# A change to a kernel

A Trainium2 kernel in raw Bass. Each change is traced through the code before it is run; then its result is given, and at the end why.

## The inputs

From the reference program:

~~~python
D_MODEL = 2048
BATCH = 1
SEQ = 256
DEPTH = 1
N_MIXERS = 3
EPS = 1e-6
SB_HEADS = 16
SB_HEAD_DIM = D_MODEL // SB_HEADS
SB_WIDTH = SB_HEADS * SB_HEAD_DIM
Q_BLOCK = 128
GM_CHUNK = 128
GM_GROUPS = 16
GM_WIDTH = D_MODEL
GM_GROUP_DIM = GM_WIDTH // GM_GROUPS
SSD_INNER = 2 * D_MODEL
SSD_HEAD_DIM = 64
SSD_HEADS = SSD_INNER // SSD_HEAD_DIM
SSD_GROUPS = 8
SSD_HPG = SSD_HEADS // SSD_GROUPS
SSD_STATE = 128
SSD_CONV = 4
SSD_CHUNK = 128
SSD_CONV_DIM = SSD_INNER + 2 * SSD_GROUPS * SSD_STATE
SSD_PROJ = SSD_INNER + SSD_CONV_DIM + SSD_HEADS
MLP_HIDDEN = 4 * D_MODEL
N_A = len(range(0, DEPTH, N_MIXERS))
N_B = len(range(1, DEPTH, N_MIXERS))
N_C = len(range(2, DEPTH, N_MIXERS))
HEAD_DIM = 64
NSA_HEADS = 16
NSA_KV_HEADS = 2
NSA_HPG = NSA_HEADS // NSA_KV_HEADS
CMP_LEN = 32
CMP_STRIDE = 16
CMP_HIDDEN = 128
SLC_BLOCK = 64
N_SELECT = 16
NSA_WINDOW = 512
FORCE_BONUS = 1e4
SWA_HEADS = 16
SWA_KV_HEADS = 2
SWA_HPG = SWA_HEADS // SWA_KV_HEADS
SWA_WINDOW = 128
def setup_inputs(seed=0):
    out = dict(first_inputs(seed))
    for name, value in second_inputs(seed + 1).items():
        if name != "x":
            out[name + "_2"] = value
    return out
def setup_inputs(seed=0):
    import zlib
    import numpy as np
    out = dict(_drawn_inputs(seed))
    spreads = {}
    factors = {'norm_mix_g': 3.796,
     'norm_mlp_g': 3.281,
     'sb_q_norm_g': 8.0,
     'sb_k_norm_g': 8.0,
     'attn_norm_2': 8.0,
     'cmp_pos_k_2': 8.0,
     'cmp_pos_v_2': 27.356,
     'sinks_2': 64.0,
     'ffn_norm_2': 64.0,
     'final_norm_2': 7.81}
    for name, (base, spread) in spreads.items():
        noise = np.random.default_rng([zlib.crc32(name.encode()), seed]).standard_normal(out[name].shape)
        drawn = base * np.exp(spread * noise) if base else spread * noise
        out[name] = jnp.asarray(drawn.astype(out[name].dtype))
    for name, factor in factors.items():
        out[name] = (out[name] * factor).astype(out[name].dtype)
    return out
~~~

## The kernel

This version passes the check below. Parts that the changes do not touch are left out, as marked.

~~~python
from contextlib import ExitStack
import concourse.bass as bass
import numpy as np
from concourse import mybir
F32 = mybir.dt.float32
F32R = mybir.dt.float32r
U32 = mybir.dt.uint32
ACT = mybir.ActivationFunctionType
ALU = mybir.AluOpType
AX = mybir.AxisListType
P = 128
SEQ = 256
TT = SEQ // P
D = 2048
# ... lines 15 to 18 left out
BANK = 512
# ... lines 20 to 26 left out
CMP_BLOCKS = 15
# ... lines 28 to 30 left out
PEER_HEADS = 8
NKEYS = 128
TOPK = 16
SLOTS = PEER_HEADS * TOPK
# ... lines 35 to 38 left out
C_IDENT, C_FLIP, C_STICK, C_TRI, C_ONES, C_IOTA, C_BLOCK = 0, 128, 256, 384, 512, 640, 656
# ... lines 40 to 71 left out
        self.sem, self.value, self.events, self.known = sem, 0, {}, None
    def tick(self, event):
        assert event not in self.events, event
        self.value += 1
        self.events[event] = self.value
        return self.sem, 1
    def at(self, event):
        return self.sem, self.known[event] if self.known else 1
# ... lines 80 to 90 left out
    def wait_ge(self, sem, value):
        if self.met.get(sem.num, 0) < value:
            self.met[sem.num] = value
            self.e.wait_ge(sem, value)
# ... lines 95 to 99 left out
NSPLIT = 3
NLOW = 2
RING = 3
UNITS = 8
UNIT = 2 * PANEL
# ... lines 105 to 119 left out
    at = 0
    for _, w, row0, n, col0, width in panels:
# ... lines 122 to 125 left out
def weight_plan(panels):
    first, cuts, pieces, sizes, places = {}, {}, {}, [], []
    for t in range(TT):
        at = 0
        for name, _, _, n, _, width in panels:
# ... lines 131 to 138 left out
def build(nc, ins, out, panels_of):
    with ExitStack() as ctx:
        def sb(name, shape, dt=F32):
            return ctx.enter_context(nc.sbuf_tensor(name, shape, dt))
        def sem(name):
            return ctx.enter_context(nc.semaphore(name))
        signals = []
        def signal(name):
            signals.append(Signal(sem(name)))
            return signals[-1]
        with ExitStack() as first_pass:
# ... lines 150 to 153 left out
            w_hi, w_lo = parts("w_hi", [P, NSPLIT, UNIT]), parts("w_lo", [P, NLOW, UNIT])
# ... lines 155 to 157 left out
        ring = sb("ring", [P, RING, UNIT])
        resid = sb("resid", [P, TT, D])
# ... lines 160 to 183 left out
        ps = [ctx.enter_context(nc.psum_tensor(f"ps{i}", [P, BANK], F32)) for i in range(8)]
# ... lines 185 to 192 left out
        def cst(at, n=P):
# ... lines 194 to 197 left out
        stick, tri, ones = cst(C_STICK), cst(C_TRI), cst(C_ONES)
# ... lines 199 to 229 left out
        e_buf, et_buf = region(2048, 2, BANK), region(3072, 2, BANK)
# ... lines 231 to 242 left out
        slot_f = region(8512, 3, HS)
        cand_of = [region(5120 + 1024 * h, HALF, TOPK * TOPK) for h in range(2)]
# ... lines 245 to 257 stand in the diff
        gain_in["final"] = sem("gain_final_in")
        const_in, qk_in, sink_in = sem("const_in"), sem("qk_gain_in"), sem("sink_in")
        onehot_in, table_in, bias_out = sem("onehot_in"), sem("table_in"), sem("bias_out")
        w1_in = sem("cmp_w1_in")
        pos_in, w2_in = sem("cmp_pos_in"), sem("cmp_w2_in")
        bias_in = [sem(f"bias{i}_in") for i in range(4)]
        subkeys_in = sem("subkeys_in")
        row_in = [sem(f"row{i}_in") for i in range(NROWS)]
        stored_out = [sem(f"stored_out{t}") for t in range(TT)]
        act_steps, dve_steps = sem("act_steps"), sem("dve_steps")
        hi_split, lo_split, unit_used = signal("hi_split"), signal("lo_split"), signal("unit_used")
# ... lines 269 to 279 left out
        cleared, pair_turned, pair_copied = signal("cleared"), signal("pair_turned"), signal("pair_copied")
        doubled, double_turned, double_taken = signal("doubled"), signal("double_turned"), signal("double_taken")
        pos_turned, pos_taken, flat_made = signal("pos_turned"), signal("pos_taken"), signal("flat_made")
        cmp_hidden, cmp_gelu, cmp_out, cmp_taken = (signal(n) for n in (
            "cmp_hidden", "cmp_gelu", "cmp_out", "cmp_taken"))
        gate_exp, gate_made, bias_turned, bias_back = (signal(n) for n in (
            "gate_exp", "gate_made", "bias_turned", "bias_back"))
        c_logits, c_shifted, c_exp, c_turned, c_taken = (signal(n) for n in (
            "c_logits", "c_shifted", "c_exp", "c_turned", "c_taken"))
        u_logits, u_maxed, u_negated, u_exp = (signal(n) for n in ("u_logits", "u_maxed", "u_negated", "u_exp"))
        u_turned, u_copied, u_valued, c_valued = (signal(n) for n in (
            "u_turned", "u_copied", "u_valued", "c_valued"))
        weighed, sink_sum, sink_exp, sink_done = (signal(n) for n in (
            "weighed", "sink_sum", "sink_exp", "sink_done"))
        mix_turned, mix_hi, mix_lo = signal("mix_turned"), signal("mix_hi"), signal("mix_lo")
        sub_turned, sub_taken = signal("sub_turned"), signal("sub_taken")
        qp_turned, qp_copied, score_made, score_copied = (signal(n) for n in (
            "qp_turned", "qp_copied", "score_made", "score_copied"))
        chosen, route_cut, route_exp = signal("chosen"), signal("route_cut"), signal("route_exp")
        dotted, gelu_made, added_row = signal("dotted"), signal("gelu_made"), signal("added_row")
        out_squared, out_made = signal("out_squared"), signal("out_made")
        RESIDUAL = ("wo", "out", "mix")
        def taken(t, name, j):
            return (taken_dve if name[0] in RESIDUAL else taken_act).at((t, name, j))
        def x_ready(stage, t, g):
            return (x_hi if t else x_lo).at((stage, t, g))
        HG = [BANK // P // (t + 1) for t in range(TT)]
        NG = [HEADS1 // HG[t] for t in range(TT)]
        def o_ready(t, g):
            return (o_hi if t else o_lo).at((t, g))
        def hid_ready(t, j, i):
# ... lines 311 to 313 left out
        UNIT_LIST = []
        for t in range(TT):
            per = 2 - t
            us = [("a", g, [(kind, h0 + i) for i in range(per) for kind in "sw"])
# ... lines 318 to 340 left out
            at = (KV_VS if kind == "s" else KV_VW) + h // HPG2 * HD2
            return kvg[kb][:, at:at + HD2]
# ... lines 343 to 348 stand in the diff
        def tensor(e):
            q = Seat(e)
            free = [None] * 8
            def wait_free(bank):
                if free[bank]:
                    q.wait_ge(*free[bank])
            def turn(bank, srcs):
                for i, src in enumerate(srcs):
                    made = e.transpose(ps[bank][:, i * P:(i + 1) * P], src, ident)
                return made
            def gemm(t, name, x, banks, wait_x, at_u=None, start=True, stop=True):
                bank_cuts = list(zip(banks, cuts[name]))
                for u in range(UNITS):
# ... lines 362 to 365 left out
                    if t == 0:
                        hi, lo = x
                        q.wait_ge(*hi_split.at(n))
                        for xs in (hi, lo):
                            for k, at in ks:
                                for bank, (c, m) in bank_cuts:
# ... lines 372 to 374 left out
                                    e.matmul(ps[bank][:, :m], xs[:, k, :], unit(w_hi, n)[:, at + c:at + c + m],
                                             start=begin, stop=False, **nochk)
                        q.wait_ge(*lo_split.at(n))
                        for k, at in ks:
                            for bank, (c, m) in bank_cuts:
# ... lines 380 to 392 stand in the diff
                        at_u(u)
                if stop:
                    for j, bank in enumerate(banks):
                        free[bank] = taken(t, name, j)
            def norm_group(stage, t, src, g):
# ... lines 398 to 400 left out
                turn(4 + g, [src[:, k * P:(k + 1) * P] for k in range(4 * g, 4 * g + 4)]).then_inc(
# ... lines 402 to 413 left out
            def bias_tables():
# ... lines 415 to 421 left out
                for t in range(TT):
                    wait_free(6 + t)
                    for c in range(CMP_BLOCKS):
                        col = C_OHC + OHC_BASE + t * P - CMP_STRIDE * c - (CMP_LEN - 1)
                        mm = e.matmul(ps[6 + t][:, c * HEADS2:(c + 1) * HEADS2], onehot_b[:, col:col + P],
                                      table[:, 0:HEADS2], start=True, stop=True)
                    mm.then_inc(*bias_made.tick(("cmp", t)))
# ... lines 429 to 439 left out
            def turn_queries(t, panel):
                for i in range(2):
                    for j in range(2):
                        q.wait_ge(*taken(t, ("wq", panel), j))
# ... lines 444 to 447 left out
            def score(t, panel):
                q.wait_ge(*sub_taken.at(0))
                for i in range(2):
                    q.wait_ge(*qp_copied.at((t, panel, i)))
                    wait_free(6 + i)
                    for k in range(4 * i, 4 * i + 4):
                        mm = e.matmul(ps[6 + i][:, k % 4 * P:(k % 4 + 1) * P], qp_t[:, k, :], sub_t[:, k % 2, :],
                                      start=True, stop=True, **nochk)
                    mm.then_inc(*score_made.tick((t, panel, i)))
# ... lines 457 to 464 left out
            def forward(t):
# ... lines 466 to 493 left out
                def stick_scores(g):
# ... lines 495 to 499 left out
                    for i in range(HG[t]):
                        h = g * HG[t] + i
                        for kb in range(t + 1):
                            c = i * width + kb * P
                            mm = e.matmul(z[:, c:c + P], k_t[kb][:, h, :], q_t[:, h, :], start=i == 0 and kb == 0, stop=False,
                                          **nochk)
                        mm = e.matmul(z[:, c:c + P], ident, stick, start=False, stop=True, **nochk)
                    mm.then_inc(*z_scored.tick((t, g)))
                def stick_sums(g):
                    z = ps[g % 4]
                    q.wait_ge(*softplus.at((t, g)))
                    for i in range(HG[t]):
                        c = i * width
                        for kb in range(t + 1):
                            mm = e.matmul(z[:, c + kb * P:c + (kb + 1) * P], tri, z_b[:, g % 2, c + kb * P:c + (kb + 1) * P],
                                          start=False, stop=kb == t, **nochk)
                        if t:
                            mm = e.matmul(z[:, c:c + P], ones, z_b[:, g % 2, c + P:c + 2 * P], start=False, stop=True, **nochk)
                    mm.then_inc(*z_summed.tick((t, g)))
                    free[g % 4] = stick_a.at((t, g))
                def stick_values(g):
# ... lines 521 to 527 left out
                    for i in range(HG[t]):
                        h = g * HG[t] + i
                        for kb in range(t + 1):
                            c = i * width + kb * P
                            mm = e.matmul(o[:, i * P:(i + 1) * P], v_tok[kb][:, h * P:(h + 1) * P], z_a[:, g % 2, c:c + P],
# ... lines 533 to 579 left out
                def turn_pairs(panel):
                    for i in range(2):
                        bank = 4 + i
                        for j in range(2):
                            q.wait_ge(*taken(t, ("q2", panel), j))
# ... lines 585 to 594 left out
                def compress_hidden(which):
# ... lines 596 to 598 left out
                    for k in range(DK):
                        mm = e.matmul(ps[6][:, :2 * CMP_BLOCKS], w1[:, which, k, :], flat[:, k, :],
                                      start=(k == 0), stop=(k == DK - 1))
                    mm.then_inc(*cmp_hidden.tick((t, which)))
# ... lines 603 to 628 left out
                def compressed_logits():
# ... lines 630 to 632 left out
                    for h in range(HEADS2):
                        mm = e.matmul(ps[6][:, h * CMP_BLOCKS:(h + 1) * CMP_BLOCKS], q2_t[:, h // 2, :],
                                      ckz[:, h // HPG2, h % 2, :CMP_BLOCKS], start=True, stop=True, **nochk)
                    mm.then_inc(*c_logits.tick(t))
                def compressed_turn():
                    n_cmp = HPG2 * CMP_BLOCKS
                    q.wait_ge(*c_exp.at(t))
                    for g in range(GROUPS2):
                        mm = e.transpose(ps[6][:n_cmp, g * P:(g + 1) * P], e_buf[:, 0, g * n_cmp:(g + 1) * n_cmp], ident)
                    mm.then_inc(*c_turned.tick(t))
# ... lines 643 to 672 left out
                us = UNIT_LIST[t]
                def unit_logits(n):
# ... lines 675 to 677 left out
                    q.wait_ge(*pair_copied.at((t, 1 if us[n][0] == "b" else 0, 1)))
                    for i, part in enumerate(us[n][2]):
                        for kb in range(t + 1):
                            c = i * width + kb * P
                            mm = e.matmul(ps[bank][:, c:c + P], part_query(part), part_keys(part, kb), start=True,
                                          stop=True, **nochk)
                    mm.then_inc(*u_logits.tick((t, n)))
                    free[bank] = u_maxed.at((t, n, len(us[n][2]) - 1))
                def unit_turn(n):
                    bank = 2 + n % 2
                    q.wait_ge(*u_exp.at((t, n, len(us[n][2]) - 1)))
                    wait_free(bank)
                    turn(bank, [e_buf[:, n % 2, j * P:(j + 1) * P] for j in range(4)]).then_inc(*u_turned.tick((t, n)))
                    free[bank] = u_copied.at((t, n))
                def unit_weigh(n):
                    q.wait_ge(*u_copied.at((t, n)))
                    g, i = divmod(n, PER_A[t])
                    if i == 0:
                        if g:
                            for j, bank in enumerate((6, 4, 5)):
                                free[bank] = weighed.at((t, g - 1, j))
                        wait_free(4)
                        wait_free(5)
                    for i, part in enumerate(us[n][2]):
                        bank, col = part_out(part)
                        for kb in range(t + 1):
                            c = i * width + kb * P
                            mm = e.matmul(ps[bank][:, col:col + HD2], et_buf[:, n % 2, c:c + P], part_values(part, kb),
                                          start=kb == 0, stop=kb == t, **nochk)
                    mm.then_inc(*u_valued.tick((t, n)))
# ... lines 708 to 756 left out
                gemm(t, ("wq", 0), xs, (0, 1), normed_x("n4", t), late_groups("n4", t, xn))
                gemm(t, ("wq", 1), xs, (2, 3), normed_x("n4", t), queries(t, 0))
# ... lines 759 to 761 left out
            score(1, 1)
        def scalar(e):
# ... lines 764 to 779 stand in the diff
                    free()
                for j, (bank, (c, m)) in enumerate(zip(banks, cuts[name])):
                    e.activation(dst[:, c:c + m], ps[bank][:, :m], func).then_inc(*taken_act.tick((t, name, j)))
            def square_bank(stage, t, dst, b):
                cols = slice(b * BANK, (b + 1) * BANK)
                e.activation(dst[:, cols], resid[:, t, cols], ACT.Square, accum_out=ss[:, b:b + 1]).then_inc(
                    *squared.tick((stage, t, b)))
            def root(event, dst, src, width):
                q.wait_ge(*mean_made.at(event))
                q.wait_ge(*started.at("eps"))
                e.activation(dst, src, ACT.Sqrt, scale=1.0 / width, bias=eps_col).then_inc(*rooted.tick(event))
            def norm_group(stage, t, g):
                q.wait_ge(*x_turned.at((stage, t, g)))
                dst = (act32 if t else act_hi)[:, 4 * g:4 * g + 4, :]
                e.activation(dst, ps[4 + g][:, :].rearrange("p (k q) -> p k q", k=4), ACT.Copy).then_inc(
# ... lines 795 to 800 left out
            def queries_in(t, panel):
                for i in range(2):
# ... lines 803 to 805 left out
                    e.activation(qp_t[:, 4 * i:4 * i + 4, :], ps[4 + i][:, :].rearrange("p (k q) -> p k q", k=4),
                                 ACT.Copy).then_inc(*qp_copied.tick((t, panel, i)))
            def scores_in(t, panel):
                for i in range(2):
                    r0 = panel * 8 + 4 * i
                    q.wait_ge(*score_made.at((t, panel, i)))
                    e.activation(scores[:, r0:r0 + 4, :], ps[6 + i][:, :].rearrange("p (k q) -> p k q", k=4),
                                 ACT.Copy).then_inc(*score_copied.tick((t, panel, i)))
# ... lines 814 to 820 left out
            def slot_weights(t):
                q.wait_ge(*dotted.at((t, SLOTS - 1)))
                q.wait_ge(*route_cut.at((t, 1)))
                e.activation(route[:, t, :], route[:, t, :], ACT.Exp).then_inc(*route_exp.tick(t))
                e.activation(hidden[:, t, :], hidden[:, t, :], ACT.Gelu_apprx_tanh).then_inc(*gelu_made.tick(t))
            def forward(t):
# ... lines 827 to 831 left out
                def heads(p):
                    dst, h0 = (q_t if p < 2 else k_t[t]), (p % 2) * 8
                    def at_u(u):
                        if u == 0:
                            for j in range(2):
                                q.wait_ge(*taken(t, ("qkv", p), j))
# ... lines 838 to 841 left out
                        if u == 6:
                            for i in range(2):
# ... lines 844 to 846 left out
                                if t and p == 2:
                                    q.wait_ge(*u_turned.at((0, len(UNIT_LIST[0]) - 1)))
# ... lines 849 to 860 left out
                for g in range(4 if t else 2):
                    if t:
                        q.wait_ge(*used(0, ("wq", 1)))
# ... lines 864 to 889 left out
                def stick_take(g):
                    dst = (act32 if t else act_hi)[:, g * HG[t]:(g + 1) * HG[t], :]
                    q.wait_ge(*stick_o.at((t, g)))
                    q.wait_ge(*used(t, ("qkv", 5)))
# ... lines 894 to 899 stand in the diff
                        stick_logs(g)
                    if 1 <= g <= NG[t]:
                        stick_weights(g - 1)
                def norm(stage, name, dst, free, both_panels=True):
                    for b in range(2 if both_panels else 0, 4):
                        q.wait_ge(*taken_dve.at((t, name, b % 2 if both_panels else b)))
                        free()
# ... lines 907 to 924 left out
                def hidden_in(j, i):
                    src = ps[4 + i][:, :].rearrange("p (k q) -> p k q", k=4)
# ... lines 927 to 929 left out
                    if t:
                        e.activation(hid32[:, 4 * i:4 * i + 4, :], src, ACT.Square).then_inc(*hid_squared.tick((t, j, i)))
# ... lines 932 to 935 left out
                    else:
                        q.wait_ge(*o_lo.at((t, NG[t] - 1)))
                    e.activation(b, src, ACT.Square).then_inc(*hid_squared.tick((t, j, i)))
                    q.wait_ge(*hid_squared.at((t, j, i)))
                    e.activation(hid_hi[:, 4 * i:4 * i + 4, :], b, ACT.Copy).then_inc(*hid_hi_in.tick((t, j, i)))
# ... lines 941 to 950 left out
                for j in range(NH):
                    panel(t, ("in", j), late_groups("n2", t) if j == 0 else hidden_turns(j - 1))
                    def slab_free(j=j):
                        q.wait_ge(*(x_turned.at(("n2", t, 3)) if j < 2 else hid_turned.at((t, j - 2, 1))))
# ... lines 955 to 962 stand in the diff
                norm("n3", ("out", NH - 1), wide, hidden_free, both_panels=False)
                def pairs_in(p):
                    for i in range(2):
                        q.wait_ge(*pair_turned.at((t, p, i)))
                        e.activation(q2_t[:, p * 8 + 4 * i:p * 8 + 4 * i + 4, :],
                                     ps[4 + i][:, :].rearrange("p (k q) -> p k q", k=4), ACT.Copy,
                                     scale=HD2 ** -0.5).then_inc(*pair_copied.tick((t, p, i)))
                def bias_in_place(half, i):
# ... lines 971 to 973 left out
                    e.activation(two, ps[7][:, :], ACT.Copy).then_inc(*bias_back.tick((t, half, i)))
# ... lines 975 to 1008 left out
                us = UNIT_LIST[t]
                def unit_exps(n):
# ... lines 1011 to 1013 left out
                    for i, part in enumerate(us[n][2]):
# ... lines 1015 to 1017 left out
                def take_mix(i):
                    bank = i % 2 + (6 if i < 2 else 4)
                    q.wait_ge(*mix_turned.at((t, i)))
                    q.wait_ge(*used(t, ("q2", 1)))
# ... lines 1022 to 1029 stand in the diff
                            bias_in_place(1, j)
# ... lines 1031 to 1036 stand in the diff
                    take_mix(i)
                def second_half(u):
                    if u == 2:
                        for i in range(2, 4):
                            take_mix(i)
                def hid_free():
                    q.wait_ge(*used(t, ("out", NH - 1)))
                    if t:
                        q.wait_ge(*dotted.at((0, SLOTS - 1)))
# ... lines 1046 to 1048 left out
                panel(t, ("wq", 0), late_groups("n4", t))
                evacuate(t, ("wq", 0), slab[:, 0, :], (0, 1), free=lambda: q.wait_ge(*mix_turned.at((t, 1))))
                def next_squares(u):
                    queries(t, 0)(u)
                    if t == 0 and u == 5:
                        q.wait_ge(x_in[2], 16)
                        q.wait_ge(*u_valued.at((0, len(us) - 1)))
# ... lines 1056 to 1059 left out
                evacuate(t, ("wq", 1), slab[:, 1, :], (2, 3), free=lambda: q.wait_ge(*mix_turned.at((t, 3))))
# ... lines 1061 to 1065 left out
            for t in range(TT):
                q.wait_ge(*added_row.at((t, SLOTS - 1)))
                e.activation(out_rows[t], resid[:, t, :], ACT.Square, accum_out=ms[:, t:t + 1]).then_inc(
# ... lines 1069 to 1072 left out
        def vector(e):
            q = Seat(e, dve_steps)
            def split(n):
                if n < T1:
# ... lines 1077 to 1090 stand in the diff
                col0 = name[1] * PANEL if name[0] != "out" else 0
                q.wait_ge(*used(t, name))
                for j, (bank, (c, m)) in enumerate(zip(banks, cuts[name])):
                    at = resid[:, t, col0 + c:col0 + c + m]
                    e.tensor_tensor(at, ps[bank][:, :m], at, ALU.add).then_inc(*taken_dve.tick((t, name, j)))
            def norm_group(stage, t, dst, g):
                cols = slice(g * BANK, (g + 1) * BANK)
                e.scalar_tensor_tensor(dst[:, cols], resid[:, t, cols], rs[:, 0:1], gain[:, cols], ALU.mult,
                                       ALU.mult).then_inc(*normed.tick((stage, t, g)))
            def low_group(stage, t, g):
                if t == 0:
                    ks = slice(4 * g, 4 * g + 4)
                    q.wait_ge(*x_hi.at((stage, t, g)))
                    e.tensor_tensor(act_lo[:, ks, :], ps[4 + g][:, :].rearrange("p (k q) -> p k q", k=4),
                                    act_hi[:, ks, :].bitcast(F32), ALU.subtract).then_inc(*x_lo.tick((stage, t, g)))
# ... lines 1106 to 1138 left out
            def route_half(t, half):
# ... lines 1140 to 1183 left out
                e.tensor_tensor(wt, top[:, :, :], top[:, :, 0:1].to_broadcast([P, HALF, TOPK]), ALU.subtract).then_inc(
                    *route_cut.tick((t, half)))
                yield
            def routing(t):
                yield from route_half(t, 0)
                yield from route_half(t, 1)
# ... lines 1190 to 1210 left out
            def slot_sums(t):
                for j in range(SLOTS):
# ... lines 1213 to 1217 left out
                    e.scalar_tensor_tensor(resid[:, t, :], rows[s][:, :], route[:, t, j:j + 1], resid[:, t, :],
                                           ALU.mult, ALU.add).then_inc(*added_row.tick((t, j)))
                    yield
            def slots(t):
                yield from slot_dots(t)
# ... lines 1223 to 1234 stand in the diff
                        late_groups("n1", 0)(u)
                        if u == 5:
# ... lines 1237 to 1242 stand in the diff
                        e.tensor_copy(bias_sb[:, half, :], ps[4 + half][:HEADS2, :TOE]).then_inc(*bias_taken.tick(half))
                    for tt in range(TT):
                        q.wait_ge(*bias_made.at(("cmp", tt)))
# ... lines 1246 to 1289 left out
                def stick_take(g):
                    if t == 0:
                        hs = slice(g * HG[t], (g + 1) * HG[t])
                        q.wait_ge(*o_hi.at((t, g)))
                        e.tensor_tensor(act_lo[:, hs, :], ps[4 + g % 4][:, :HG[t] * P].rearrange("p (k q) -> p k q", q=P),
                                        act_hi[:, hs, :].bitcast(F32), ALU.subtract).then_inc(*o_lo.tick((t, g)))
                for g in range(NG[t] + 2):
                    if g >= 2:
                        stick_take(g - 2)
# ... lines 1299 to 1305 stand in the diff
                add_residual(t, ("wo", 1), (2, 3))
                norm("n2", t, wide)
                if t:
                    q.wait_ge(*stick_o.at((t, NG[t] - 1)))
                    e.memset(late[:, 0:1536], 0.0).then_inc(*cleared.tick(1))
                def hidden_in(j, i):
                    if t == 0:
                        ks = slice(4 * i, 4 * i + 4)
                        q.wait_ge(*hid_hi_in.at((t, j, i)))
                        e.tensor_tensor(hid_lo[:, ks, :], square[:, i, :].rearrange("p (k q) -> p k q", k=4),
                                        hid_hi[:, ks, :].bitcast(F32), ALU.subtract).then_inc(*hid_lo_in.tick((t, j, i)))
# ... lines 1317 to 1333 left out
                def double(name, src, col, i):
# ... lines 1335 to 1339 left out
                    if t and i < 2:
                        q.wait_ge(*u_valued.at((0, len(UNIT_LIST[0]) - 1)))
# ... lines 1342 to 1360 left out
                def flatten(which):
# ... lines 1362 to 1365 left out
                    for g in range(GROUPS2):
                        for l in range(2):
                            r = slice(l * HD2, (l + 1) * HD2)
                            src = ckv_t[r, which, g, l:l + 1]
                            view = bass.AP(tensor=src.tensor, offset=src.offset,
                                           ap=[list(src.ap[0]), [2, DK], [CMP_STRIDE, CMP_BLOCKS]])
                            made = e.tensor_tensor(flat[r, :, g * CMP_BLOCKS:(g + 1) * CMP_BLOCKS], view,
                                                   pos_t[r, which, :].unsqueeze(2).to_broadcast([HD2, DK, CMP_BLOCKS]),
                                                   ALU.add)
                            if (g, l) != (1, 1):
                                made.then_inc(*q.step())
                    made.then_inc(*flat_made.tick((t, which)))
# ... lines 1378 to 1410 left out
                def compressed_shift():
# ... lines 1412 to 1418 left out
                    e.tensor_tensor(ec, ec, keep_max[:, :].unsqueeze(2).to_broadcast([P, HEADS2, CMP_BLOCKS]),
                                    ALU.subtract).then_inc(*c_shifted.tick(t))
# ... lines 1421 to 1462 left out
                us = UNIT_LIST[t]
                width = (t + 1) * P
                def unit_max(n):
                    kind, _, parts = us[n]
# ... lines 1467 to 1469 left out
                    q.wait_ge(*(u_turned.at((t, n - 2)) if n >= 2 else c_turned.at(t)))
# ... lines 1471 to 1488 left out
                def unit_copy(n):
                    u = n % 2
                    q.wait_ge(*u_turned.at((t, n)))
                    if n >= 2:
                        q.wait_ge(*u_valued.at((t, n - 2)))
                    e.tensor_copy(et_buf[:, u, :], ps[2 + u][:, :]).then_inc(*u_copied.tick((t, n)))
                def weigh(g):
# ... lines 1496 to 1498 left out
                    q.wait_ge(*u_exp.at((t, n, len(us[n][2]) - 1)))
# ... lines 1500 to 1512 left out
                    q.wait_ge(*u_valued.at((t, n)))
                    for p in range(2):
                        q.wait_ge(*pair_copied.at((t, p, 1)))
                    for i, bank in enumerate((6, 4, 5)):
                        w = part[:, :, i].unsqueeze(2).to_broadcast([P, HPG2, HD2])
                        src = ps[bank][:, :].rearrange("p (h d) -> p h d", d=HD2)
                        if i == 2:
                            q.wait_ge(*q.stepped())
                        e.tensor_tensor(tmp if i else dst, src, w, ALU.mult).then_inc(*weighed.tick((t, g, i)))
# ... lines 1522 to 1525 left out
                def with_sinks():
                    n = len(us) - 1
                    q.wait_ge(*u_exp.at((t, n, len(us[n][2]) - 1)))
# ... lines 1529 to 1533 left out
                    q.wait_ge(*u_valued.at((t, n)))
# ... lines 1535 to 1540 left out
                def low_mix(i):
                    if t == 0:
                        bank = i % 2 + (6 if i < 2 else 4)
                        ks = slice(4 * i, 4 * i + 4)
                        q.wait_ge(*mix_hi.at((t, i)))
                        e.tensor_tensor(act_lo[:, ks, :], ps[bank][:, :].rearrange("p (k q) -> p k q", k=4),
# ... lines 1547 to 1561 stand in the diff
                def second_half(u):
                    if u == 3:
                        for i in range(2, 4):
# ... lines 1565 to 1570 left out
                panel(t, ("wq", 0), late_groups("n4", t))
                def next_norm(u):
                    if t == 0 and u == 6:
                        norm("n1", 1, x_flat[1])
# ... lines 1575 to 1588 stand in the diff
                q.wait_ge(*q.stepped())
                q.wait_ge(gain_in["final"], 16)
                e.scalar_tensor_tensor(out_rows[t], resid[:, t, :], rs[:, t:t + 1], gain, ALU.mult,
                                       ALU.mult).then_inc(*out_made.tick(t))
        def gpsimd(e):
            q = Seat(e)
            for i, name in enumerate(("cmp_pos_k_2", "cmp_pos_v_2")):
# ... lines 1596 to 1603 left out
            for n in range(2 * TT * SLOTS):
# ... lines 1605 to 1607 left out
                if before < 0:
                    q.wait_ge(*unit_used.at(T1 - 1))
                elif before // SLOTS % 2 == 0:
                    q.wait_ge(*dotted.at((before // (2 * SLOTS), before % SLOTS)))
                else:
                    q.wait_ge(*added_row.at((before // (2 * SLOTS), before % SLOTS)))
                e.indirect_dma_start(rows[s][:, :], None, tables[which], bass.IndirectOffsetOnAxis(
                    ap=expert[:, t, j:j + 1], axis=0)).then_inc(row_in[s], 16)
        def sync(e):
            q = Seat(e)
            for i in range(2):
                cols = slice(i * PANEL, (i + 1) * PANEL)
                e.dma_start(resid[:, 0, cols], ins["x"][0, 0:P, cols]).then_inc(x_in[i], 16)
# ... lines 1621 to 1624 left out
            def load_w1(t):
                q.wait_ge(*(stick_o.at((1, NG[1] - 1)) if t else hid_lo_in.at((0, NH - 1, 1))))
# ... lines 1627 to 1634 left out
            def before(t, name, u):
                last_unit = [len(us[0][2]) - 1 for us in UNIT_LIST]
                if u == RING and name == ("wo", 0):
# ... lines 1638 to 1644 stand in the diff
                if u == 0 and name == ("in", 2):
                    load_gain("n3", t, "attn_norm_2", ("n2", t))
                if u == RING and name == ("kv",):
# ... lines 1648 to 1650 left out
                if t and u == RING and name == ("mix", 0):
# ... lines 1652 to 1654 left out
                if u == 0 and name == ("mix", 1):
                    q.wait_ge(*u_maxed.at((t, len(UNIT_LIST[t]) - 1, last_unit[t])))
                    load_gain("n4", t, "ffn_norm_2", ("n3", t))
                if t == 0 and u == 0 and name == ("wq", 1):
                    load_gain("n1", 1, "norm_mix_g", ("n4", 0))
            names = [name for name, *_ in panels_of]
            for t in range(TT):
                for name in names:
# ... lines 1663 to 1672 stand in the diff
                            for i, g in enumerate(("sb_q_norm_g", "sb_k_norm_g")):
                                e.dma_start(qk_gain[:, i:i + 1], ins[g][0].rearrange("(d o) -> d o", o=1)).then_inc(
                                    qk_in, 16)
# ... lines 1676 to 1721 left out
~~~

## The check

Each version is built for the chip and then run in the instruction-level simulator with its race detector on. The run must end, and the outputs must be finite and agree with the reference within bounds. A version can fail by a data race, a semaphore race, a deadlock, NaN or inf, wrong values, a read of memory that it has not written, or a refusal by the build. The simulator fills memory that was never written with NaN and refuses most reads of bytes that still belong to an earlier tile. The race detector takes semaphore waits and drains, with what follows from them, as order. Queue order serves between TensorE's matmuls and transposes, except in the row-tile case below; on another engine it does not order a compute instruction's write after an earlier compute instruction's read, whatever the distance. It also counts as data races, when nothing orders them, two engines on one PSUM bank and 32-partition quadrant, reads included; two matmuls from different row tiles of one tiling mode into one bank and quadrant; and two Pool instructions in which different Q7 cores both read or both write the same 16 partitions, the cores being counted from each operand's start partition. A wait on an engine's compute instruction covers its earlier compute instructions. Most reads of SBUF or PSUM bytes last written under another tensor's name are refused, padding included.

## Change 1, to the kernel above

~~~diff
--- before.py
+++ after.py
@@ -245,13 +245,29 @@
         onehot_of = [region(5120 + 1024 * h, HS, TOPK) for h in range(2)]
         first, cuts, pieces, sizes, places = weight_plan(panels_of)
         T1 = first[1, ("qkv", 0)]
+        places_in = [ring[:, i, :] for i in range(RING)] + [resid[:, 1, :]]
+        SHARED_UNTIL = first[0, ("wq", 0)]
+        slot_of, use_of, previous, last_user, uses = [], [], [], [-1] * len(places_in), [0] * len(places_in)
+        for n in range(len(sizes)):
+            s = min(range(RING + (n < SHARED_UNTIL)), key=lambda i: last_user[i])
+            slot_of.append(s)
+            use_of.append(uses[s])
+            previous.append(last_user[s])
+            last_user[s] = n
+            uses[s] += 1
+        def landed(n):
+            return places_in[slot_of[n]][:, :sizes[n]]
+        def has_landed(n):
+            return landing[slot_of[n]], 16 * (use_of[n] + 1)
+        def landing_free(n):
+            return (lo_split if n < T1 else unit_used).at(n)
         def unit(mem, n):
             return mem[:, n % mem.shape[1], :sizes[n]]
         def used(t, name, u=UNITS - 1):
             return unit_used.at(first[t, name] + u)
         def chunk_no(name, u):
             return [(u * len(pieces[name]) + i, at) for i, at in pieces[name]]
-        landing = [sem(f"weights_in{i}") for i in range(RING)]
+        landing = [sem(f"weights_in{i}") for i in range(RING + 1)]
         x_in = [sem(f"x{i}_in") for i in range(3)]
         STAGES = ("n1", "n2", "n3", "n4")
         gain_in = {(s, t): sem(f"gain_{s}{t}_in") for s in STAGES for t in range(TT)}
@@ -343,6 +359,16 @@
         def part_out(part):
             kind, h = part
             return 4 + (h // HPG2 if kind == "b" else "sw".index(kind)), h % HPG2 * HD2
+        slot_steps = {}
+        for name, *_ in panels_of:
+            for u in range(UNITS):
+                slot_steps[name, u] = (u % 2) if name != ("qkv", 0) or u > 2 else 0
+            if name == ("qkv", 5):
+                slot_steps.update({("stick", g): 2 for g in range(NG[1] + 2)})
+            if name == ("q2", 1):
+                slot_steps.update({("mixer", n): 2 for n in range(len(UNIT_LIST[1]))})
+        made = np.cumsum(list(slot_steps.values()))
+        ALL_DOTTED = list(slot_steps)[int(np.argmax(made >= SLOTS))]
         def weigh_at(t, n):
             g, i = divmod(n, PER_A[t])
             return g - 1 if i == 1 and g > 0 else None
@@ -380,13 +406,13 @@
                                 mm = e.matmul(ps[bank][:, :m], hi[:, k, :], unit(w_lo, n)[:, at + c:at + c + m],
                                               start=False, stop=ends and k == ks[-1][0], **nochk)
                     else:
-                        q.wait_ge(landing[n % RING], 16 * (n // RING + 1))
+                        q.wait_ge(*has_landed(n))
                         for k, at in ks:
                             for bank, (c, m) in bank_cuts:
                                 begin = opens and k == 0
                                 if begin:
                                     wait_free(bank)
-                                mm = e.matmul(ps[bank][:, :m], x[:, k, :], unit(ring, n)[:, at + c:at + c + m],
+                                mm = e.matmul(ps[bank][:, :m], x[:, k, :], landed(n)[:, at + c:at + c + m],
                                               start=begin, stop=ends and k == ks[-1][0], **nochk)
                     mm.then_inc(*unit_used.tick(n))
                     if at_u:
@@ -764,16 +790,18 @@
             q = Seat(e, act_steps)
             def split(n):
                 if n < T1:
-                    q.wait_ge(landing[n % RING], 16 * (n // RING + 1))
+                    q.wait_ge(*has_landed(n))
                     if n >= NSPLIT:
                         q.wait_ge(*unit_used.at(n - NSPLIT))
-                    e.activation(unit(w_hi, n), unit(ring, n), ACT.Copy).then_inc(*hi_split.tick(n))
+                    e.activation(unit(w_hi, n), landed(n), ACT.Copy).then_inc(*hi_split.tick(n))
             def panel(t, name, at_u=None):
                 for u in range(UNITS):
                     if t == 0:
                         split(first[t, name] + u + NSPLIT - 1)
                     if at_u:
                         at_u(u)
+                    if t and (name, u) == ALL_DOTTED:
+                        slot_weights(0)
             def evacuate(t, name, dst, banks, func=ACT.Copy, free=None):
                 q.wait_ge(*used(t, name))
                 if free:
@@ -894,6 +922,8 @@
                     e.activation(dst, ps[4 + g % 4][:, :HG[t] * P].rearrange("p (k q) -> p k q", q=P), ACT.Copy).then_inc(
                         *o_hi.tick((t, g)))
                 for g in range(NG[t] + 2):
+                    if t and ("stick", g) == ALL_DOTTED:
+                        slot_weights(0)
                     if g >= 2:
                         stick_take(g - 2)
                     if g < NG[t]:
@@ -955,8 +985,6 @@
                     evacuate(t, ("in", j), slab[:, j % 2, :], (6, 7) if j else (0, 1), ACT.Relu, slab_free)
                     if j > 0:
                         panel(t, ("out", j - 1), last_hidden(6, 0) if j == NH - 1 else None)
-                        if t and j == 6:
-                            slot_weights(0)
                 panel(t, ("out", NH - 1), last_hidden(1, 1))
                 def hidden_free():
                     q.wait_ge(*hid_turned.at((t, NH - 1, 1)))
@@ -1022,8 +1050,17 @@
                     e.activation((act32 if t else act_hi)[:, 4 * i:4 * i + 4, :],
                                  ps[bank][:, :].rearrange("p (k q) -> p k q", k=4), ACT.Copy).then_inc(
                         *mix_hi.tick((t, i)))
+                def unit_copy(n):
+                    q.wait_ge(*u_turned.at((t, n)))
+                    if n >= 2:
+                        q.wait_ge(*u_valued.at((t, n - 2)))
+                    e.activation(et_buf[:, n % 2, :], ps[2 + n % 2][:, :], ACT.Copy).then_inc(*u_copied.tick((t, n)))
                 for n in range(len(us)):
                     unit_exps(n)
+                    if t and n >= 1:
+                        unit_copy(n - 1)
+                    if t and ("mixer", n) == ALL_DOTTED:
+                        slot_weights(0)
                     g, i = divmod(n, PER_A[t])
                     if t and (g, i) == (1, 4):
                         for j in range(4):
@@ -1031,6 +1068,8 @@
                     if t and (g, i) == (2, 2):
                         for j in range(4, 8):
                             bias_in_place(1, j)
+                if t:
+                    unit_copy(len(us) - 1)
                 q.wait_ge(*sink_sum.at(t))
                 e.activation(keep_max[:, :], keep_max[:, :], ACT.Exp).then_inc(*sink_exp.tick(t))
                 for i in range(2):
@@ -1077,14 +1116,15 @@
                     q.wait_ge(*hi_split.at(n))
                     if n >= NLOW:
                         q.wait_ge(*unit_used.at(n - NLOW))
-                    e.tensor_tensor(unit(w_lo, n), unit(ring, n), unit(w_hi, n).bitcast(F32), ALU.subtract).then_inc(
+                    e.tensor_tensor(unit(w_lo, n), landed(n), unit(w_hi, n).bitcast(F32), ALU.subtract).then_inc(
                         *lo_split.tick(n))
             def panel(t, name, at_u=None):
                 for u in range(UNITS):
                     if t == 0:
                         split(first[t, name] + u + NLOW - 1)
-                    else:
-                        slot_step()
+                    elif slot_steps[name, u]:
+                        q.wait_ge(*unit_used.at(first[t, name] + u - 2))
+                        slot_tiles(slot_steps[name, u])
                     if at_u:
                         at_u(u)
             def add_residual(t, name, banks):
@@ -1223,12 +1263,12 @@
                 slot_gates(t)
                 yield from slot_sums(t)
             first_routing, first_slots = routing(0), slots(0)
-            def slot_step():
-                for i in range(8):
-                    if next(first_routing, "done") == "done":
-                        if i == 0:
-                            next(first_slots, None)
-                        break
+            def route_steps(n):
+                for _ in range(n):
+                    next(first_routing, None)
+            def slot_tiles(n):
+                for _ in range(n):
+                    next(first_slots, None)
             def forward(t):
                 def first_panel(u):
                     if t == 0:
@@ -1237,6 +1277,8 @@
                             bias_tables()
                         if u == 7:
                             small_takes()
+                    else:
+                        route_steps(80 if u == 0 else 12)
                 def bias_tables():
                     for half in range(2):
                         q.wait_ge(*bias_made.at(half))
@@ -1299,7 +1341,7 @@
                     if g < NG[t]:
                         stick_softplus(g)
                     if t:
-                        slot_step()
+                        slot_tiles(slot_steps["stick", g])
                 panel(t, ("wo", 0))
                 add_residual(t, ("wo", 0), (0, 1))
                 panel(t, ("wo", 1))
@@ -1547,15 +1589,16 @@
                                         act_hi[:, ks, :].bitcast(F32), ALU.subtract).then_inc(*mix_lo.tick((t, i)))
                 for n in range(len(us)):
                     unit_max(n)
-                    if n >= 1:
+                    if t == 0 and n >= 1:
                         unit_copy(n - 1)
                     if weigh_at(t, n) is not None:
                         weigh(weigh_at(t, n))
                     if t:
-                        slot_step()
+                        slot_tiles(slot_steps["mixer", n])
                 q.wait_ge(*q.stepped())
                 e.tensor_tensor(keep_max[:, :], keep_max[:, :], sink[:, :], ALU.add).then_inc(*sink_sum.tick(t))
-                unit_copy(len(us) - 1)
+                if t == 0:
+                    unit_copy(len(us) - 1)
                 with_sinks()
                 for i in range(2):
                     low_mix(i)
@@ -1575,14 +1618,15 @@
                 panel(t, ("wq", 1), next_norm)
             for t in range(TT):
                 forward(t)
-            last_routing = routing(1)
-            for i, _ in enumerate(last_routing):
-                if i % 5 == 4:
-                    slot_step()
+            for i, _ in enumerate(route_half(1, 0)):
+                if i % 4 == 3:
+                    slot_tiles(1)
             for _ in first_slots:
                 pass
-            for _ in slots(1):
-                pass
+            last_slots, last_route = slots(1), route_half(1, 1)
+            for _ in last_slots:
+                for _ in range(4):
+                    next(last_route, None)
             for t in range(TT):
                 q.wait_ge(*rooted.at(("out", t)))
                 e.reciprocal(rs[:, t:t + 1], rs[:, t:t + 1]).then_inc(*q.step())
@@ -1638,7 +1682,8 @@
                     if t:
                         q.wait_ge(*stick_o.at((1, NG[1] - 1)))
                     load_gain("n2", t, "norm_mlp_g", ("n1", t))
-                if u == 0 and name == ("wo", 0) and t == 0:
+                if u == 0 and name == ("wq", 0) and t == 0:
+                    q.wait_ge(*landing_free(last_user[RING]))
                     e.dma_start(resid[:, 1, :], ins["x"][0, P:2 * P, :]).then_inc(x_in[2], 16)
                 if u == 0 and name == ("kv",):
                     load_w1(t)
@@ -1663,10 +1708,10 @@
                     for u in range(UNITS):
                         n = first[t, name] + u
                         before(t, name, u)
-                        if n >= RING:
-                            q.wait_ge(*(lo_split if n - RING < T1 else unit_used).at(n - RING))
+                        if previous[n] >= 0:
+                            q.wait_ge(*landing_free(previous[n]))
                         src = ins["weights"][places[n]:places[n] + P * sizes[n]].rearrange("(p n) -> p n", p=P)
-                        e.dma_start(unit(ring, n), src).then_inc(landing[n % RING], 16)
+                        e.dma_start(landed(n), src).then_inc(landing[slot_of[n]], 16)
                         if n == 0:
                             load_gain("n1", 0, "norm_mix_g", None)
                             e.dma_start(const[:, :], ins["const"]).then_inc(const_in, 16)
~~~

### Trace

1. The hunks in order.
   - Setup: `places_in` is three ring slots plus `resid[:, 1, :]`. New are `slot_of`, `use_of`, `previous`, `last_user`, `landed`, `has_landed`, `landing_free`, and a fourth landing semaphore.
   - Planning: `slot_steps` and `ALL_DOTTED`.
   - Tensor, scalar and vector: the operands go through `landed(n)`, and the landing waits of tensor and scalar through `has_landed(n)`.
   - Scalar: `slot_weights(0)` moves from `j == 6` to `ALL_DOTTED`. For t=1, `unit_copy` (PSUM banks 2 and 3 into `et_buf`) moves from vector to scalar.
   - Vector: `slot_step` becomes `route_steps` and `slot_tiles`, panels gain a `unit_used` wait, and the tail interleaves `route_half(1, 1)` with `slots(1)`.
   - Sync: the load of x's second half moves from `("wo", 0)` to `("wq", 0)`, and weights go to `landed(n)`.

2. Slot rotation. All `last_user` are -1, so n=0,1,2,3 take slots 0,1,2,3 and n=4 takes slot 0 with `previous` 0 and `use_of` 1, waiting for 32. From `SHARED_UNTIL` on, only slots 0 to 2 are candidates. UNIT is 2*PANEL; x arrives in two PANEL columns of D=2048, so a unit of 2048 floats exactly fits a `resid` row.

3. Can a landing wait be met by the wrong increment? The next DMA to a slot follows `landing_free(previous[n])`. For n < T1 that is `lo_split`; vector's subtraction waits `hi_split`, and scalar waited `has_landed` before it. Both reads and the earlier wait therefore precede the next increment. For n >= T1 `unit_used` follows the PE's landing wait. Each slot has its own semaphore. No race here.

4. Can x overwrite live weights in `resid[:, 1, :]`? The DMA waits `landing_free(last_user[RING])`, where `last_user` holds its final value, the last unit below `first[0, ("wq", 0)]`. The readers are finished by that wait. x's first printed consumer waits `q.wait_ge(x_in[2], 16)` in wq 1 at u=5. The tensor name is the same for both contents, so no foreign-name read arises.

5. Does that wait deadlock sync? The first wq load now depends on a `lo_split` of some unit N-1 to N-4, N being wq's first. Scalar reaches `split(N)` at panel position N-2 and blocks. Vector's `lo_split(N-1)` is at its position N-2, needing `hi_split(N-1)` (scalar position N-3) and `unit_used(N-3)`. Neither needs weight N; scalar's `second_half` work was at u=2. The chain drains.

6. Count of `slot_steps`. qkv 0 gives u=3,5,7: 3. The other five qkv give 20, total 23. HG is [4, 2], NG[1]=8, so sticks give 10*2=20: 43. wo: 51. With eight hidden panels, in and out add 64: 115. kv adds 4 and two q2 panels add 8: 127. Mixer 0 adds 2: 129. If kv precedes q2, `ALL_DOTTED` is ("mixer", 0).

7. Does dictionary order match execution? If kv came between q2 1 and the mixer, vector would reach dot 128 and the gates at mixer 0 while scalar's call stood at mixer 2, a cycle. `take_mix` guards its overwrite of the activation buffer with `used(t, ("q2", 1))`, which makes q2 1 the last reader; kv is then earlier. The dictionary order agrees with this.

8. At mixer 0 vector runs `unit_max(0)` then `slot_tiles(2)`: the first call is dot 127, the second enters the gates, which depend on the Gelu. Scalar runs `unit_exps(0)`, which needs only unit 0's maxima, then `slot_weights(0)`, which waits `dotted` 127 and `route_cut` (0, 1). No cycle, provided routing has ended.

9. Routing budget: 80 at u=0 and 12 at seven more units, 164 steps. The yields of `route_half` are left out, as is gpsimd's wait on `chosen`. The first dot, at u=3, has 104 route steps behind it, enough for half 0 if a half is about 80. The tail's first dot of t=1 has half 0 complete and half 1 unstarted, so it also needs that wait to be per half; `route_cut.tick((t, half))` shows events of that grain. Nothing printed contradicts it.

10. Half 0 reads heads 0 to 3, score rows 0 to 7, which `r0 = panel * 8 + 4 * i` puts in panel 0, scored during wq 1. Half 1 needs panel 1; PE and scalar produce it without a later vector action being visible. Blocking there only delays vector.

11. The new panel wait `unit_used.at(first[t, name] + u - 2)` has odd u. For u=1 it is the prior panel's last unit; for u=7 it is unit 5. Can unit 5 need vector work not yet issued? For t=1 `low_group` does nothing, and vector's earlier `at_u` calls are already issued. It closes on the printed lines.

12. `unit_copy` on scalar. It reads banks 2 and 3 after `u_turned(n)` and writes `et_buf[n % 2]` after `u_valued(n-2)`; PE's next transposition has `free[bank] = u_copied`. Scalar may read PSUM and write SBUF. Older vector accesses to that scratch are covered by the chain `u_maxed`, `u_exp`, `u_turned`.

13. Waits lost to vector with the removed copies: `u_turned(n)` and `u_valued(n-2)`. `unit_max` keeps `u_turned(n-2)`, which includes that unit's exponentials; `weigh` and `with_sinks` still wait `u_valued`. Those needs remain covered.

14. Scalar order: `unit_exps(n)`, `unit_copy(n-1)`. The latter needs a PE transpose of n-1, whose exponentials scalar already issued, and `u_valued(n-3)`, whose copy was issued two trips earlier. At n=12 `bias_in_place` follows copy 11. If PE put its bias turns after `unit_weigh(12)`, a cycle would form; those PE lines are left out, so no fault is claimed.

15. Dots now last to mixer 0 rather than ending before `j == 6`. `hid_free` for n4 still waits `dotted.at((0, SLOTS - 1))`. The dots' scratch and their overlap with route scratch are left out. The tail consumes up to 4 route steps per slot, 256 before slot 64, ahead of half 1's need.

16. Weighing: no printed line yields a fault. The riskiest access is weights landing in `resid[:, 1, :]`, closed by `q.wait_ge(*landing_free(last_user[RING]))`. Remaining risk is a deadlock through the unseen routing counts or PE order, then a scratch race. A pass is forecast.

Verdict before the run: it passes the check (chance of passing: 73 in 100).

### Result

The version deadlocked.

~~~text
DeadlockException: Deadlock detected!
simulate(): machine quiescent with 27 timeline(s) still parked — deadlock:
  core 0 I-11949: parked on SemWait { wait: SyncWait { sync_type: semaphore, id: 213, ant_name: Some("chosen"), wait_mode: sem_ge_imm, wait_value: Some(1), wait_reg: None }, receive_overhead_ns: 8 }
  core 0 I-14476: parked on SemWait { wait: SyncWait { sync_type: semaphore, id: 140, ant_name: Some("lo_split"), wait_mode: sem_ge_imm, wait_value: Some(226), wait_reg: None }, receive_overhead_ns: 0 }
  core 0 I-3691: parked on SemWait { wait: SyncWait { sync_type: semaphore, id: 197, ant_name: Some("u_copied"), wait_mode: sem_ge_imm, wait_value: Some(25), wait_reg: None }, receive_overhead_ns: 12 }
  core 0 I-7604: parked on SemWait { wait: SyncWait { sync_type: semaphore, id: 194, ant_name: Some("u_negated"), wait_mode: sem_ge_imm, wait_value: Some(4), wait_reg: None }, receive_overhead_ns: 8 }
[cut]
~~~

## Trying a fix

The third line waits for `u_copied` 25, the others for `chosen` 1, `lo_split` 226 and `u_negated` 4. `Signal.tick` numbers events in the order in which the code emits them, and `tensor`, `scalar`, `vector` are likely emitted as printed. `unit_copy` now ticks `u_copied` for t=1 in scalar, before vector's t=0 ticks. With likely 24 units at t=1, (1, 0) to (1, 23) take 1 to 24, so (0, 0) takes 25. At run time vector copies first and the semaphore shows 1. PE thus stays in `unit_weigh(0)` of t=0, and the other waits likely follow from that. Scalar's new `u_copied.tick` set it off. One count needs one ticking engine: a signal per t, chosen behind the old name, also covers left-out users. No other printed signal gained a second engine.

~~~diff
--- before.py
+++ after.py
@@ -304,6 +304,11 @@
             "c_logits", "c_shifted", "c_exp", "c_turned", "c_taken"))
         u_logits, u_maxed, u_negated, u_exp = (signal(n) for n in ("u_logits", "u_maxed", "u_negated", "u_exp"))
-        u_turned, u_copied, u_valued, c_valued = (signal(n) for n in (
-            "u_turned", "u_copied", "u_valued", "c_valued"))
+        u_turned, copied_dve, copied_act, u_valued, c_valued = (signal(n) for n in (
+            "u_turned", "u_copied", "u_copied_act", "u_valued", "c_valued"))
+        class u_copied:
+            def tick(event):
+                return (copied_act if event[0] else copied_dve).tick(event)
+            def at(event):
+                return (copied_act if event[0] else copied_dve).at(event)
         weighed, sink_sum, sink_exp, sink_done = (signal(n) for n in (
             "weighed", "sink_sum", "sink_exp", "sink_done"))
~~~

Event (0, 0) becomes 1 on vector's semaphore and (1, 0) becomes 1 on scalar's, so emission order and run order agree and PE passes `unit_weigh(0)`. One more semaphore is taken; the ids in the message, up to 213, leave room below 256. The first fault hid all of t=1: the bias turns near unit 12, the grain of the wait on `chosen` and the scratch of the longer dots rest on left-out lines. A pass is more likely than not. Chance of passing: 66 in 100.

The patched version passed the check.

The pass confirms that the shared count was the fault and that no later one stops the run: the bias turns near unit 12 and the wait on `chosen` hold. The patched version was not run on a chip. It cures the fault, adds no order, keeps the scalar copies and costs one semaphore. "One count needs one ticking engine" is too strong: two engines may share a count if waits keep their increments in an order that agrees with the recorded numbers. The order of the engine programs and the 24 units rest on left-out lines, as the try says.

## Why change 1 failed

The deciding rule is in the code. `tick` numbers a Signal's events as the engine programs are written (`self.value += 1`), and `at` waits for that recorded number. The increments numbered up to that number must therefore be able to run without the wait, and each later-numbered one must be ordered after the wait or after those. Before the change one function, `vector`, ticked every copy, t=0 before t=1, and the two orders agreed.

The calls that write the programs are left out. On a chip the encoded value could not be reached either, so it would hang (not run).

The trace in hindsight. Step 12 went wrong. It accepted "PE's next transposition has `free[bank] = u_copied`" as proof of order, taking the name for the event and never working out its value. Steps 13 and 14 checked lost waits and engine order on the same assumption.

The diff leaves the `if t == 0` copies in `vector` beside the `if t` copies in `scalar` on one Signal, and numbering them in the printed order of the functions was enough. The pair `taken_dve` and `taken_act` already shows one Signal per engine.

Step 16 did name deadlock as the leading risk, but through routing counts or TensorE order, neither of which is the cause. Its statement that no printed line yields a fault was false.

The recount of step 9 (164 route steps, 104 before the first dot) holds. Step 6's 129 at mixer 0 counts only the panels whose names are printed. The list itself is left out, and the wait on `lo_split` suggests 28 panels before the mixer where step 6 counts 27, so that figure is not confirmed. A 28th panel would bring the count to 131 before the mixer, past 128, so the placing of the last dot at mixer 0 in steps 8 and 15 is not confirmed either. The patched version leaves the slot rotation and the routing unchanged.

To carry over. When a change moves some of a signal's increments to another engine, number the events in program-writing order and compare with the run order. A recorded count is sound for a wait if the increments numbered up to it can all run without that wait, and each later-numbered one is ordered after the wait or after those increments. The counted ones may run in any order among themselves.
